# A change to a kernel

A Trainium2 kernel in raw Bass. Each change is traced through the code before it is run; then its result is given, and at the end why.

## The inputs

From the reference program:

~~~python
D_MODEL = 2048
BATCH = 1
SEQ = 256
DEPTH = 1
MIX_W = D_MODEL
GROUP_W = MIX_W // 4
HEAD_DIM = 64
CONV_A_CH = GROUP_W
CONV_A_K = 3
SWA_HEADS = GROUP_W // HEAD_DIM
SWA_KV_HEADS = 2
SWA_WINDOW = 128
SSM_D_INNER = GROUP_W
SSM_HEADDIM = 64
SSM_HEADS = SSM_D_INNER // SSM_HEADDIM
SSM_GROUPS = 2
SSM_STATE = 128
SSM_CONV_K = 4
SSM_CHUNK = 128
SSM_XBC = SSM_D_INNER + 2 * SSM_GROUPS * SSM_STATE
SB_HEADS = GROUP_W // HEAD_DIM
Q_BLOCK = 128
N_EXPERTS = 16
N_EXPERT_GROUPS = 4
EXPERTS_PER_GROUP = N_EXPERTS // N_EXPERT_GROUPS
TOPK_GROUPS = 1
TOP_K = 2
D_FF = 1024
MOE_BLOCK = 128
N_MOD = 6
EPS = 1e-6
IN_A = 3 * CONV_A_CH
IN_B = SWA_HEADS * HEAD_DIM + 2 * SWA_KV_HEADS * HEAD_DIM
IN_C = SSM_D_INNER + SSM_XBC + SSM_HEADS
IN_D = 3 * SB_HEADS * HEAD_DIM
IN_DIM = IN_A + IN_B + IN_C + IN_D
kernel_name = "hybrid_parallel_groups_adaln_moe"
_drawn_inputs = setup_inputs
def setup_inputs(seed: int = 0) -> dict:
    key = jax.random.key(seed)
    ks = jax.random.split(key, 32)
    f32 = jnp.float32
    L, D = DEPTH, D_MODEL
    def nrm(k, shape, scale):
        return jax.random.normal(k, shape, f32) * scale
    dt0 = jnp.exp(jax.random.uniform(ks[14], (L, SSM_HEADS), f32, math.log(1e-3), math.log(1e-1)))
    return {
        "x": nrm(ks[0], (BATCH, SEQ, D), 1.0),
        "c": nrm(ks[1], (BATCH, D), 1.0),
        "w_mod": nrm(ks[2], (L, D, N_MOD * D), 0.5 * D ** -0.5),
        "b_mod": nrm(ks[3], (L, N_MOD * D), 0.01),
        "norm1_g": 1.0 + nrm(ks[4], (L, D), 0.02),
        "norm2_g": 1.0 + nrm(ks[5], (L, D), 0.02),
        "w_in": nrm(ks[6], (L, D, IN_DIM), D ** -0.5),
        "w_out": nrm(ks[7], (L, MIX_W, D), MIX_W ** -0.5),
        "conv_a_w": nrm(ks[8], (L, CONV_A_K, CONV_A_CH), CONV_A_K ** -0.5),
        "gn_a": 1.0 + nrm(ks[9], (L, GROUP_W), 0.02),
        "attn_sinks": nrm(ks[10], (L, SWA_HEADS), 1.0),
        "gn_b": 1.0 + nrm(ks[11], (L, GROUP_W), 0.02),
        "ssm_conv_w": nrm(ks[12], (L, SSM_CONV_K, SSM_XBC), SSM_CONV_K ** -0.5),
        "ssm_conv_b": nrm(ks[13], (L, SSM_XBC), 0.01),
        "dt_bias": dt0 + jnp.log(-jnp.expm1(-dt0)),
        "a_log": jnp.log(jax.random.uniform(ks[15], (L, SSM_HEADS), f32, 1.0, 16.0)),
        "d_skip": 1.0 + nrm(ks[16], (L, SSM_HEADS), 0.1),
        "ssm_norm_g": 1.0 + nrm(ks[17], (L, SSM_D_INNER), 0.02),
        "gn_d": 1.0 + nrm(ks[18], (L, GROUP_W), 0.02),
        "router_w": nrm(ks[19], (D, N_EXPERTS), D ** -0.5),
        "router_bias": nrm(ks[20], (N_EXPERTS,), 0.01),
        "moe_w_gate": nrm(ks[21], (L, N_EXPERTS, D, D_FF), D ** -0.5),
        "moe_w_up": nrm(ks[22], (L, N_EXPERTS, D, D_FF), D ** -0.5),
        "moe_w_down": nrm(ks[23], (L, N_EXPERTS, D_FF, D), D_FF ** -0.5),
        "final_g": 1.0 + nrm(ks[24], (D,), 0.02),
    }
def setup_inputs(seed=0):
    import zlib
    import numpy as np
    out = dict(_drawn_inputs(seed))
    spreads = {}
    factors = {'gn_a': 35.52,
     'gn_b': 41.034,
     'ssm_conv_b': 4.682,
     'ssm_norm_g': 43.319,
     'gn_d': 33.188,
     'final_g': 8.312,
     'norm2_g': 4.732}
    for name, (base, spread) in spreads.items():
        noise = np.random.default_rng([zlib.crc32(name.encode()), seed]).standard_normal(out[name].shape)
        drawn = base * np.exp(spread * noise) if base else spread * noise
        out[name] = __import__('jax').numpy.asarray(drawn.astype(out[name].dtype))
    for name, factor in factors.items():
        out[name] = (out[name] * factor).astype(out[name].dtype)
    return out
~~~

## The kernel

This version passes the check below. Parts that the changes do not touch are left out, as marked.

~~~python
from contextlib import ExitStack
import numpy as np
import concourse.bass as bass
from concourse import mybir
F32 = mybir.dt.float32
I32 = mybir.dt.int32
ALU = mybir.AluOpType
ACT = mybir.ActivationFunctionType
AX = mybir.AxisListType.X
D = 2048
SEQ = 256
P = 128
NT = SEQ // P
KT = D // P
GW = 512
NE = 16
FF = 1024
EXPERT = D * FF
EPS = 1e-6
SLOT = 4096
NSLOT = 6
NSLOT_B = 4
XH = 64
NOVER = 4
NV = NE + NOVER
BIG = 1e30
A_B, A_C, A_X = 0, 512, 1024
B_Q, B_KV = 1536, 2048
C_Z, C_XS, C_BC, C_DT = 2304, 2816, 3328, 3840
D_Q, D_K, D_V = 3848, 4360, 4872
GROUPS = [D_Q, D_K, D_V, C_XS, C_BC, B_Q, B_KV, C_Z, A_B, A_C, A_X]
G_DQ, G_DK, G_DV, G_XS, G_BC, G_BQ, G_BKV, G_Z, G_AB, G_AC, G_AX = range(11)
STEPS = [
    ("g", 3, 0), ("D1", 0), ("g", 3, 1), ("D2", 0), ("g", 4, 0), ("D3", 0), ("D1", 1), ("g", 4, 1),
    ("D2", 1), ("g", 5, 0), ("D3", 1), ("N", 3), ("DT", 0), ("g", 5, 1), ("C0", 0), ("g", 6, 1), ("C1", 0),
    ("g", 7, 0), ("C2", 0), ("g", 7, 1), ("C1", 1), ("g", 8, 0), ("C2", 1), ("g", 8, 1), ("N", 2),
    ("g", 9, 0), ("B1", 0), ("g", 9, 1), ("B2", 0), ("g", 10, 0), ("B3", 0), ("B1", 1), ("g", 10, 1), ("B2", 1),
    ("wo", 0, 0), ("B3", 1), ("N", 0), ("wo", 1, 0), ("N", 1), ("M", 0), ("wo", 0, 1), ("M", 1),
    ("wo", 1, 1), ("wo", 2, 0), ("M", 2), ("R", 0), ("wo", 2, 1), ("R", 1), ("wo", 3, 0), ("R", 2),
    ("wo", 3, 1), ("R", 3), ("M", 3),
]
# ... lines 42 to 56 left out
def trunk(nc, x, c, w_mod, b_mod, norm1_g, norm2_g, w_in, w_out, conv_a_w, gn_a, attn_sinks, gn_b,
# ... lines 58 to 60 left out
    with ctx:
        mem = ctx.enter_context(nc.sbuf_tensor("mem", [P, 53120], F32))
        itab = ctx.enter_context(nc.sbuf_tensor("itab", [1, 64], I32))
        ps = ctx.enter_context(nc.psum_tensor("ps", [P, 4096], F32))
        def at(start, *shape):
            n = int(np.prod(shape))
            a = mem[:, start:start + n]
            if len(shape) == 2:
                a = a.rearrange("p (a b) -> p a b", b=shape[1])
            elif len(shape) == 3:
                a = a.rearrange("p (a b c) -> p a b c", b=shape[1], c=shape[2])
            return a
        def bank(b, n=1):
            return ps[:, 512 * b:512 * (b + n)]
        H1 = NSLOT * SLOT
        ACC_A, ACC_B = H1 + 4096, H1 + 8192
        REST = H1 + 12288
        X1, YT, XG, CONST = REST, REST + 4096, REST + 8192, REST + 8192 + 6144
        WC = NSLOT_B * SLOT
        WD = WC + 5120
        h1T = at(H1, KT, SEQ)
        acc = [None, at(ACC_B, 4096), at(ACC_A, 4096)]
        xtok = at(X1, NT, D)
        yT = at(YT, KT, SEQ)
        dq, dk, dv = at(X1, 4, SEQ), at(X1 + 1024, 4, SEQ), at(X1 + 2048, NT, GW)
        ab, ac, au = at(X1, 4, SEQ), at(X1 + 1024, 4, SEQ), at(X1 + 2048, 4, SEQ + 2)
        kdup = at(X1 + 3088, 2, SEQ)
# ... lines 88 to 92 left out
        vB = at(XG + 5400, NT, P)
        ACT_TILES = 7
        prod = at(YT, KT, 2 * P)
        red = at(XG + 2072, NT, 2 * P)
        diag = at(XG + 2584, NT, P)
        b1 = at(XG + 2840, 32)
        params_b = at(XG + P, P)
        params = at(XG, P)
        wo_tmp = at(XG, NT, GW)
# ... lines 102 to 120 left out
        RT = H1 + 2688
        rt = [RT]
        def route(*shape):
            a = at(rt[0], *shape)
            rt[0] += int(np.prod(shape))
            return a
# ... lines 127 to 145 left out
        def small(*shape):
            a = at(cur[0], *shape)
            cur[0] += int(np.prod(shape))
            return a
        ident, ones = small(P), small(P)
# ... lines 151 to 155 left out
        cols = small(P)
# ... lines 157 to 159 left out
        cond, mod1, a1 = small(16), small(32), small(16)
# ... lines 161 to 171 left out
        NPAR = 116
        sems = {}
        def ev(name):
            if name not in sems:
                sems[name] = ctx.enter_context(nc.semaphore(name))
            return sems[name]
        ITEMS = stream()
        where = {it: n for n, it in enumerate(ITEMS)}
        NITEMS = len(ITEMS)
        slot_full = [ev(f"slot_full{s}") for s in range(NSLOT)]
        mod_used, proj_used = ev("mod_used"), ev("proj_used")
# ... lines 183 to 185 left out
        pe_no = {it: n for n, it in enumerate(pes)}
        NFIRST = KT + KT // 2
        slot_of = [n % NSLOT if n < NFIRST else (n - NFIRST) % NSLOT_B for n in range(NITEMS)]
        def last_in(slot, before):
            return max((n for n in range(before) if slot_of[n] == slot), default=None)
        def transfers(last, slot):
            return sum(2 if ITEMS[n][0] == "cols" else 1 for n in range(last + 1) if slot_of[n] == slot)
        FILLS = [transfers(NITEMS - 1, s) for s in range(NSLOT)]
        def used(it):
            if it[0] == "cols":
                return ev("cols_summed"), it[1] + 1
            return (mod_used, mod_no[it] + 1) if it[0] == "mod" else (proj_used, pe_no[it] + 1)
        def arrived(eng, it):
            n = where[it]
            eng.wait_ge(slot_full[slot_of[n]], 16 * transfers(n, slot_of[n]))
            return at(slot_of[n] * SLOT, SLOT)
        def bcast_rows(src, n, rows=P):
            return bass.AP(src.tensor, src.offset, [[0, rows], [1, n]])
        def loop_sems(tag):
            return {n: ev(f"{tag}_{n}") for n in (
                "slot_used", "onehot_ready", "gathered", "xg_ready", "pg_transposed", "pg_ready", "silu_done",
                "hid_ready", "hid_transposed", "xg_scaled", "squared", "hidT_act", "hidT_dve", "y_ready", "combined", "added_lo", "added_hi")}
        main, over = loop_sems("main"), loop_sems("over")
        block = ctx.enter_context(nc.Block())
        @block.sync
        def _(sp):
            sp.dma_start(mem[0:16, XG:XG + P], c.rearrange("b (k p) -> (b k) p", p=P)).then_inc(ev("params_in"), 16)
            sp.dma_start(mem[16:32, XG:XG + P], norm1_g.rearrange("b (k p) -> (b k) p", p=P)).then_inc(ev("params_in"), 16)
            sp.dma_start(mem[32:44, XG:XG + P], conv_a_w.rearrange("b w (k p) -> (b w k) p", p=P)).then_inc(ev("params_in"), 16)
            sp.dma_start(mem[44:76, XG:XG + P], ssm_conv_w.rearrange("b w (k p) -> (b w k) p", p=P)).then_inc(ev("params_in"), 16)
            sp.dma_start(mem[76:84, XG:XG + P], ssm_conv_b.rearrange("b (k p) -> (b k) p", p=P)).then_inc(ev("params_in"), 16)
            for i, g in enumerate((gn_a, gn_b, ssm_norm_g, gn_d)):
                sp.dma_start(mem[84 + 4 * i:88 + 4 * i, XG:XG + P], g.rearrange("b (k p) -> (b k) p", p=P)).then_inc(ev("params_in"), 16)
            sp.dma_start(mem[100:116, XG:XG + P], norm2_g.rearrange("b (k p) -> (b k) p", p=P)).then_inc(ev("params_in"), 16)
            sp.dma_start(mem[0:32, XG + P:XG + 2 * P], b_mod[:, 0:4096].rearrange("b (k p) -> (b k) p", p=P)).then_inc(ev("params_in"), 16)
            for n, it in enumerate(ITEMS):
                slot = slot_of[n]
                if last_in(slot, n) is not None:
                    sp.wait_ge(*used(ITEMS[last_in(slot, n)]))
                dst = at(slot * SLOT, SLOT)
                if it[0] == "mod":
                    _, r, k = it
                    src = w_mod[0, k * P:(k + 1) * P, r * 4096:(r + 1) * 4096]
                elif it[0] == "cols":
                    dst = dst.rearrange("p (r m n) -> p r m n", m=2, n=P)
                    for m in range(2):
                        src = w_mod[0, :, m * D + it[1] * P:m * D + (it[1] + 1) * P]
                        sp.dma_start(dst[:, :, m, :], src.rearrange("(r p) n -> p r n", p=P))\
                          .then_inc(slot_full[slot], 16)
                    continue
                elif it[0] == "first":
                    dst = dst[:, 0:2 * 3 * GW].rearrange("p (k n) -> p k n", k=2)
                    src = w_in[0, it[1] * 2 * P:(it[1] + 1) * 2 * P, D_Q:D_Q + 3 * GW]\
                        .rearrange("(k p) n -> p k n", p=P)
                elif it[0] == "g":
                    _, g, half = it
                    if g == G_BKV:
                        dst = dst.rearrange("p (k n) -> p k n", n=256)
                        src = w_in[0, :, B_KV:B_KV + 256].rearrange("(k p) n -> p k n", p=P)
                    else:
                        dst = dst.rearrange("p (k n) -> p k n", n=512)
                        src = w_in[0, half * 1024:(half + 1) * 1024, GROUPS[g]:GROUPS[g] + 512]\
                            .rearrange("(k p) n -> p k n", p=P)
                else:
                    _, n4, half = it
                    r0 = 1024 * (1 - half)
                    dst = dst.rearrange("p (k n) -> p k n", n=512)
                    src = w_out[0, r0:r0 + 1024, n4 * 512:(n4 + 1) * 512].rearrange("(k p) n -> p k n", p=P)
                sp.dma_start(dst, src).then_inc(slot_full[slot], 16)
            def expert_chunk(j, start, sem=None, count=None):
                if sem is not None:
                    sp.wait_ge(sem, count)
                if j < 8:
                    w, first, pitch, width = (moe_w_gate, moe_w_up)[j % 2], (j // 2) * 512 * FF, FF, FF
                else:
                    w, first, pitch, width = moe_w_down, (j - 8) * 512, D, 512
                tiles = SLOT // width
                src = bass.AP(w.tensor, start + first, [[pitch, P], [P * pitch, tiles], [1, width]])
                dst = at((j % NSLOT) * SLOT, SLOT).rearrange("p (k n) -> p k n", n=width)
                sp.dma_start(dst, src).then_inc(slot_full[j % NSLOT], 16)
# ... lines 266 to 286 left out
                def first_element(at_v):
                    e = sp.value_load(itab[0:1, bass.ds(at_v, 1)], min_val=0, max_val=NE - 1)
                    return e * EXPERT, (e * 2) * (EXPERT // 2)
# ... lines 290 to 314 left out
            def select(m, op, fill, base, step, mult, name):
                nc.gpsimd.affine_select(out=m, in_=m, compare_op=op, fill=fill, base=base,
                                        pattern=[[step, m.shape[1]]], channel_multiplier=mult)\
                  .then_inc(ev(name), 1)
# ... lines 319 to 337 left out
        def _(act):
            links = [0]
            def link(ins):
                links[0] += 1
                ins.then_inc(ev("act_link"), 1)
                act.wait_ge(ev("act_link"), links[0])
# ... lines 344 to 349 left out
            def multiply_cols(k):
                w = arrived(act, ("cols", k)).rearrange("p (r n) -> p r n", n=2 * P)
                if k > 0:
                    act.wait_ge(ev("red_ready"), k)
                for r in range(ACT_TILES):
                    ins = nc.scalar.activation(prod[:, r, :], w[:, r, :], ACT.Copy, scale=cond[:, r:r + 1])
                ins.then_inc(ev("cols_multiplied"), 1)
# ... lines 357 to 373 left out
            for b in range(4):
                act.wait_ge(ev("xT"), b + 1)
                nc.scalar.activation(h1T[:, 4 * b:4 * b + 4, :], bank(2 * (b % 3), 2).rearrange("p (k n) -> p k n", n=SEQ),
                                     ACT.Copy).then_inc(ev("h1_raw"), 1)
            dest = {G_DQ: (dq, 0.125), G_DK: (dk, 1.0), G_DV: (dv, 1.0), G_XS: (xraw[:, 0:4, 3:], 1.0),
                    G_BC: (xraw[:, 4:8, 3:], 1.0), G_BQ: (bq, 0.125), G_Z: (zg, 1.0), G_AB: (ab, 1.0),
                    G_AC: (ac, 1.0)}
            for k in range(1, KT):
                multiply_cols(k)
            act.wait_ge(proj_used, KT // 2)
            for n in (G_DK, G_DQ, G_DV):
                d, sc = dest[n]
                src = bank(2 * n, 2).rearrange("p (a n) -> p a n", n=d.shape[2])
                nc.scalar.activation(d, src, ACT.Copy, scale=sc).then_inc(ev("group_out"), 1)
            for s in STEPS:
                k, n = s[0], s[1]
                if k == "g" and s[2] == 1:
                    two = bank(2 * (n % 2), 2)
                    if n == G_AX:
                        continue
                    act.wait_ge(proj_used, pe_no[s] + 1)
                    if n == G_BKV:
                        for kv in range(2):
                            for a in range(2):
                                nc.scalar.activation(kdup[64 * a:64 * a + 64, kv, :], two[64 * kv:64 * kv + 64, 0:SEQ],
                                                     ACT.Copy)
                        ins = nc.scalar.activation(vB, two[:, 512:768].rearrange("p (t n) -> p t n", n=P), ACT.Copy)
                    else:
                        if n in (G_AB, G_AC):
                            act.wait_ge(ev("D_out"), 2)
                        if n == G_Z:
                            act.wait_ge(ev("conv_done"), 1)
                        d, sc = dest[n]
                        f = ACT.Silu if n == G_Z else ACT.Copy
                        ins = nc.scalar.activation(d, two.rearrange("p (k n) -> p k n", n=SEQ), f, scale=sc)
                    ins.then_inc(ev("group_out"), 1)
                elif k == "D1":
                    act.wait_ge(ev("D_scores"), n + 1)
                    if n == 1:
                        act.wait_ge(ev("D_out"), 1)
                    nc.scalar.activation(s_a, bank(4, 2).rearrange("p (h n) -> p h n", n=SEQ), ACT.Copy)
                    nc.scalar.activation(s_b.rearrange("p (a h) n -> p a h n", a=2),
                                         bank(6, 2).rearrange("p (a h n) -> p a h n", a=2, n=P)[:, :, 0:2, :],
                                         ACT.Copy).then_inc(ev("D_scores_out"), 1)
                    act.wait_ge(ev("D_scores_out"), n + 1)
                    link(nc.scalar.activation(t_all, s_all, ACT.Abs))
# ... lines 420 to 492 left out
            def take_gathered(L, u, count):
                act.wait_ge(L["gathered"], count)
                for kt in range(KT):
                    ins = nc.scalar.activation(xg[u][:, kt, 0:P], bank(4, 4)[:, kt * P:(kt + 1) * P], ACT.Identity,
                                               scale=a2[:, kt:kt + 1], bias=sh2[:, kt:kt + 1])
                ins.then_inc(L["xg_scaled"], 1)
                act.wait_ge(L["xg_scaled"], count)
                nc.scalar.activation(xg[u][:, :, P:192], xg[u][:, :, 0:XH], ACT.Copy).then_inc(L["xg_ready"], 1)
            def final_squares(L, n):
                for q in range(4):
                    if q < 2:
                        act.wait_ge(L["added_lo"], 2 * n + q)
                    else:
                        act.wait_ge(L["added_hi"], 2 * n + q - 1)
                    for t in range(NT):
                        nc.scalar.activation(junk_f, xacc[:, t, q * 512:(q + 1) * 512], ACT.Square,
                                             accum_out=ss8[:, t, q:q + 1]).then_inc(L["squared"], 1)
                        act.wait_ge(L["squared"], NT * q + t + 1)
            def expert(L, i, u):
                take_gathered(L, 1 - u, i * 2 + (u + 2))
                act.wait_ge(L["slot_used"], i * 24 + (12 * u + 8))
                nc.scalar.activation(hid, bank(0, 2), ACT.Silu).then_inc(L["silu_done"], 1)
                act.wait_ge(L["hid_transposed"], i * 2 + (u + 1))
                src = bank(4).rearrange("p (f n) -> p f n", n=P)
                nc.scalar.activation(hidT[:, 0:4, 0:P], src, ACT.Copy)
                nc.scalar.activation(hidT[:, 0:4, P:192], src[:, :, 0:XH], ACT.Copy).then_inc(L["hidT_act"], 1)
# ... lines 519 to 525 left out
            with act.If(n_over > 0):
# ... lines 527 to 530 left out
                final_squares(over, NOVER)
            nc.scalar.activation(ssf, ss8, ACT.Copy).then_inc(ev("final_squared"), 1)
            act.wait_ge(ev("final_summed"), 1)
            nc.scalar.activation(rs3, ss, ACT.Sqrt, scale=1.0 / D, bias=eps).then_inc(ev("rms3"), 1)
        @block.tensor
        def _(pe):
            mm, tr = nc.tensor.matmul, nc.tensor.transpose
            pe.wait_ge(ev("params_in"), 176)
            pe.wait_ge(ev("ident_ready"), 1)
            tr(bank(6)[:, 0:NPAR], params[0:NPAR, :], ident[0:NPAR, 0:NPAR])
            tr(bank(6)[:, P:P + 32], params_b[0:32, :], ident[0:32, 0:32]).then_inc(ev("params_T"), 1)
            def sum_cols(k):
                pe.wait_ge(ev("red_ready"), k + 1)
                for m in range(2):
                    ins = mm(bank(6 + k % 2)[:, m:m + 1], red[:, k % 2, m * P:(m + 1) * P], ones[:, 0:1],
                             start=True, stop=True)
                ins.then_inc(ev("cols_summed"), 1)
            def first_groups(k):
                pe.wait_ge(ev("h1_ready"), k + 1)
                w = arrived(pe, ("first", k // 2))[:, 0:2 * 3 * GW].rearrange("p (k n) -> p k n", k=2)[:, k % 2, :]
                for m in range(8):
                    mm(ps[:, m * SEQ:(m + 1) * SEQ], w[:, m * P:(m + 1) * P], h1T[:, k, :],
                       start=(k == 0 and m % 2 == 0), stop=(k == KT - 1 and m % 2 == 1), skip_group_check=True)
                for t in range(NT):
                    ins = mm(bank(4 + t), h1T[:, k, t * P:(t + 1) * P], w[:, 2 * GW:3 * GW],
                             start=(k == 0), stop=(k == KT - 1))
                if k % 2 == 1:
                    ins.then_inc(proj_used, 1)
            pe.wait_ge(ev("diag_ready"), 2)
            for b in range(4):
                if b == 3:
                    pe.wait_ge(ev("h1_raw"), 1)
                for kk in range(4):
# ... lines 564 to 570 left out
            pe.wait_ge(ev("h1_raw"), 4)
            for k in range(1, KT):
                sum_cols(k)
                first_groups(k - 1)
            first_groups(KT - 1)
            def group(g, half):
                if half == 0 or g == G_BKV:
                    pe.wait_ge(ev("group_out"), g - 2 if g < 5 else g - 1)
                w = arrived(pe, ("g", g, half))
                two = bank(2 * (g % 2), 2)
                if g == G_BKV:
                    w = w.rearrange("p (k n) -> p k n", n=256)
                    kk, vv = two[:, 0:SEQ], two[:, 512:768]
                    for k in range(KT):
                        mm(kk, w[:, k, 0:P], h1T[:, k, :], start=(k == 0), stop=(k == KT - 1))
                    for t in range(NT):
                        for k in range(KT):
                            ins = mm(vv[:, t * P:(t + 1) * P], h1T[:, k, t * P:(t + 1) * P], w[:, k, P:256],
                                     start=(k == 0), stop=(k == KT - 1))
                    ins.then_inc(proj_used, 1)
                    return
                w = w.rearrange("p (k n) -> p k n", n=512)
                for kk in range(8):
                    for m in range(4):
                        k = 8 * half + kk
                        ins = mm(two[:, m * SEQ:(m + 1) * SEQ], w[:, kk, m * P:(m + 1) * P], h1T[:, k, :],
                                 start=(k == 0 and m % 2 == 0), stop=(k == KT - 1 and m % 2 == 1),
                                 skip_group_check=True)
                ins.then_inc(proj_used, 1)
            def both(n):
                return bank(n).rearrange("p (j n) -> p j n", n=P)
            def values(w_a, w_b, v, head, done):
                for j in range(2):
                    for a in range(2):
                        o = bank(7)[64 * a:64 * a + 64, j * SEQ:(j + 1) * SEQ]
                        h = head(j, a)
                        mm(o, v[:, 0, h * 64:h * 64 + 64], w_a[:, 2 * a + j, :], start=True, stop=False)
                        ins = mm(o[:, P:SEQ], v[:, 1, h * 64:h * 64 + 64], w_b[:, 2 * a + j, :],
                                 start=False, stop=True)
                ins.then_inc(ev(done), 1)
            def router(n):
                for kt in range(4 * n, 4 * n + 4):
                    for t in range(NT):
                        ins = mm(bank(6)[:, t * NE:(t + 1) * NE], xaT[:, kt, t * P:(t + 1) * P], rw[:, kt, :],
                                 start=(kt == 0 and t == 0), stop=(kt == KT - 1 and t == 1), skip_group_check=True)
                return ins
            for s in STEPS:
                k, n = s[0], s[1]
                if k == "g":
                    group(n, s[2])
                elif k == "D1":
                    pe.wait_ge(ev("group_out"), 3)
                    if n == 1:
                        pe.wait_ge(ev("D_logw"), 1)
                        pe.wait_ge(ev("D_out"), 1)
                    for j in range(2):
                        for a in range(2):
                            kT, qT = dk[64 * a:64 * a + 64, 2 * n + j, :], dq[64 * a:64 * a + 64, 2 * n + j, :]
# ... lines 629 to 766 left out
                elif k == "wo":
                    half = s[2]
                    if half == 0:
# ... lines 770 to 773 left out
                        elif n == 0:
                            pe.wait_ge(ev("group_out"), 10)
                        else:
                            pe.wait_ge(ev("x1_ready"), n - 1)
                    else:
                        pe.wait_ge(ev("N_scaled1"), 1)
                        pe.wait_ge(ev("N_scaled0"), 1)
                    w = arrived(pe, s).rearrange("p (k n) -> p k n", n=512)
                    for t in range(NT):
                        for kk in range(8):
                            kt = 8 * (1 - half) + kk
                            ins = mm(bank(2 - 2 * (n % 2) + t), yT[:, kt, t * P:(t + 1) * P], w[:, kk, :],
                                     start=(half == 0 and kk == 0), stop=(half == 1 and kk == 7))
                    ins.then_inc(proj_used, 1)
            pe.wait_ge(ev("r_sel"), 1)
            mm(bank(1)[:, 0:16], strict, chosen[:, 0, :], start=True, stop=True)
            mm(bank(1)[:, 16:32], strict, chosen[:, 1, :], start=True, stop=False)
            mm(bank(1)[:, 16:32], ones, chosen[:, 0, :], start=False, stop=True)
            mm(bank(1)[:, 32:48], ones, chosen[:, 0, :], start=True, stop=False)
            mm(bank(1)[:, 32:48], ones, chosen[:, 1, :], start=False, stop=True).then_inc(ev("r_pos"), 1)
            for _ in range(5):
                mm(bank(2), ones, x1[:, 0, 0:512], start=True, stop=True)
            def many(at_v):
                return pe.value_load(itab[0:1, bass.ds(at_v, 1)], min_val=0, max_val=1)
            def gather(L, count, flag):
                pe.wait_ge(L["onehot_ready"], count)
                def columns(w):
                    for kt in range(KT):
                        for t in range(NT):
                            ins = mm(bank(4, 4)[:, kt * P:kt * P + w], x1[:, t, kt * P:(kt + 1) * P],
                                     pos1h[:, t, 0:w], start=(t == 0), stop=(t == NT - 1))
                    ins.then_inc(L["gathered"], 1)
                with pe.If(flag > 0):
                    columns(P)
                with pe.Else():
                    columns(XH)
            def transpose_gates(L, count):
                pe.wait_ge(L["xg_ready"], count)
                for r in range(2):
                    for t in range(NT):
                        ins = tr(bank(4)[:, (2 * r + t) * P:(2 * r + t + 1) * P],
                                 gate1h[:, t, XH * r:XH * r + P], ident)
                ins.then_inc(L["pg_transposed"], 1)
            def combine(L, u, q, b):
                for h in range(2):
                    c0 = q * 512 + 256 * h
                    for t in range(NT):
                        ins = mm(bank(b + t)[:, 256 * h:256 * h + 256], pgT[u][:, 2 * h + t, :],
                                 y_sb[:, c0:c0 + 256], start=True, stop=True)
                ins.then_inc(L["combined"], 1)
# ... lines 824 to 826 left out
                def chunk(j):
                    pe.wait_ge(slot_full[j % NSLOT], i * 64 + 16 * (fills[j % NSLOT] + 2 * u + j // NSLOT + 1))
                    return at((j % NSLOT) * SLOT, SLOT)
# ... lines 830 to 850 left out
                    def products(full):
                        for f in range(8):
                            for h in range(2):
                                cs = slice(256 * h, 256 * h + 256)
                                if full:
                                    ins = mm(bank(4 + q)[:, cs], hidT[:, f, XH * h:XH * h + P], w[:, f, cs],
                                             start=(f == 0 and h == 0), stop=(f == 7 and h == 1),
                                             skip_group_check=True)
                                else:
                                    ins = mm(bank(4 + q)[XH * h:XH * h + XH, cs], hidT[:, f, 0:XH], w[:, f, cs],
                                             start=(f == 0), stop=(f == 7))
                        ins.then_inc(L["slot_used"], 1)
# ... lines 863 to 896 left out
            def last_combine(L, n):
                pe.wait_ge(L["y_ready"], 4 * n + 1)
                pe.wait_ge(L["added_hi"], 2 * n + 1)
                combine(L, 1, 3, 4)
# ... lines 901 to 921 left out
        def _(dve):
            V = nc.vector
            links = [0]
            def link(ins):
                links[0] += 1
                ins.then_inc(ev("dve_link"), 1)
                dve.wait_ge(ev("dve_link"), links[0])
            def tt(o, a, b, op):
                return V.tensor_tensor(o, a, b, op)
            def over_heads(a, n, w):
                return a.unsqueeze(1).broadcast_to([P, n, w])
            def over_cols(a, n, w):
                return a.unsqueeze(2).broadcast_to([P, n, w])
            def modulate(it):
                _, r, k = it
                w = arrived(dve, it)
                if k == 0:
                    dve.wait_ge(ev(f"bias_in{r}"), 16)
                else:
                    dve.wait_ge(mod_used, mod_no[it])
                V.scalar_tensor_tensor(acc[r], w, cond[:, k:k + 1], acc[r], ALU.mult, ALU.add).then_inc(mod_used, 1)
            V.memset(eps, EPS).then_inc(ev("eps_ready"), 1)
# ... lines 944 to 946 left out
            dve.wait_ge(ev("ident_ready"), 1)
            link(V.reciprocal(rs, rs))
            for t in range(NT):
                V.tensor_scalar(diag[:, t, :], ident, rs[:, t:t + 1], None, ALU.mult).then_inc(ev("diag_ready"), 1)
            def finish_h1(k):
                dve.wait_ge(ev("cols_summed"), k + 1)
                link(tt(mod1[:, 2 * k:2 * k + 2], bank(6 + k % 2)[:, 0:2], b1.rearrange("p (m k) -> p k m", m=2)[:, k, :],
                        ALU.add))
                link(V.scalar_tensor_tensor(a1[:, k:k + 1], mod1[:, 2 * k + 1:2 * k + 2], 1.0,
                                            cols[:, c_n1 + k:c_n1 + k + 1], ALU.add, ALU.mult))
                if k % 4 == 0:
                    dve.wait_ge(ev("h1_raw"), k // 4 + 1)
                V.tensor_scalar(h1T[:, k, :], h1T[:, k, :], a1[:, k:k + 1], mod1[:, 2 * k:2 * k + 1], ALU.mult, ALU.add)\
                 .then_inc(ev("h1_ready"), 1)
            for k in range(KT):
                w = arrived(dve, ("cols", k)).rearrange("p (r n) -> p r n", n=2 * P)
# ... lines 963 to 967 left out
                if k > 1:
                    dve.wait_ge(ev("cols_summed"), k - 1)
                V.reduce_sum(red[:, k % 2, :], prod.rearrange("p r n -> p n r"), AX).then_inc(ev("red_ready"), 1)
                if k > 0:
                    finish_h1(k - 1)
            finish_h1(KT - 1)
            strict4 = over_heads(strict, 4, P)
            for n_step, s in enumerate(STEPS):
# ... lines 976 to 979 left out
                        modulate(ITEMS[at_item])
                        at_item += 1
                if s == ("g", 10, 1):
                    dve.wait_ge(ev("group_out"), 10)
                    dve.wait_ge(proj_used, pe_no[s] + 1)
                    link(V.memset(au[:, :, 0:2], 0.0))
                    V.tensor_tensor(au[:, :, 2:], bank(0, 2).rearrange("p (k n) -> p k n", n=SEQ), ac, ALU.mult)\
                     .then_inc(ev("A_gated"), 1)
                    dve.wait_ge(ev("A_gated"), 1)
                    for w in range(3):
                        for j in range(4):
                            cf = cols[:, c_ca + 4 * w + j:c_ca + 4 * w + j + 1]
                            if w == 0:
# ... lines 993 to 1016 left out
                elif k == "DT":
# ... lines 1018 to 1022 left out
                    link(V.scalar_tensor_tensor(dt, dtv, 0.0, dtw, ALU.max, ALU.add))
                    V.scalar_tensor_tensor(da.rearrange("p (t h) -> p t h", h=8), dt.rearrange("p (t h) -> p t h", h=8),
                                           -1.0, over_heads(ea, NT, 8), ALU.mult, ALU.mult).then_inc(ev("da_ready"), 1)
                    for a in range(2):
                        V.tensor_copy(dsk[64 * a:64 * a + 64, :],
                                      dsk8.rearrange("p (j a) -> p a j", a=2)[64 * a:64 * a + 64, a, :])
                    dve.wait_ge(ev("group_out"), G_BC + 1)
                    for w in range(4):
                        for j in range(8):
                            cf = cols[:, c_cw + 8 * w + j:c_cw + 8 * w + j + 1]
                            if w == 0:
                                ins = V.tensor_scalar(xc[:, j, :], xraw[:, j, 0:SEQ], cf,
                                                      cols[:, c_cb + j:c_cb + j + 1], ALU.mult, ALU.add)
# ... lines 1036 to 1038 left out
                        if w < 3:
                            link(ins)
                    ins.then_inc(ev("conv_done"), 1)
                elif k == "C0":
                    dve.wait_ge(ev("cum_done"), 1)
# ... lines 1044 to 1115 left out
                elif k == "N":
# ... lines 1117 to 1121 left out
                    elif n == 2:
                        dve.wait_ge(ev("C_y"), 2)
                        dve.wait_ge(ev("group_out"), G_Z + 1)
                        link(tt(yg, yg, zg, ALU.mult))
                    tt(squares[n], yg, yg, ALU.mult).then_inc(ev(f"N_squares{n}"), 1)
# ... lines 1127 to 1132 left out
                elif k == "wo" and s[2] == 1:
                    dve.wait_ge(proj_used, pe_no[s] + 1)
                    dve.wait_ge(ev("M_out0"), 1)
                    dve.wait_ge(ev("x_in"), 32)
                    if n > 0:
                        dve.wait_ge(ev("x1_ready"), n)
                    c5 = slice(n * 512, (n + 1) * 512)
                    link(tt(wo_tmp, bank(2 - 2 * (n % 2), 2).rearrange("p (t n) -> p t n", n=512),
                            over_heads(gate1_b[:, c5], NT, 512), ALU.mult))
                    tt(x1[:, :, c5], x1[:, :, c5], wo_tmp, ALU.add).then_inc(ev("x1_ready"), 1)
                elif s == ("M", 1):
                    dve.wait_ge(ev("M_summed1"), 1)
                    link(V.tensor_copy(sh2, bank(7)[:, 0:16]))
                    tt(rw_sh, rw, over_cols(sh2, KT, NE), ALU.mult).then_inc(ev("rw_sh_ready"), 1)
# ... lines 1147 to 1154 left out
            def per(a):
                return over_cols(a, NT, NE)
# ... lines 1157 to 1180 left out
            def first_best(o, v, n):
                link(V.reduce_max(r1, v, AX))
                link(tt(o, v, over_cols(r1, NT, n), ALU.is_equal))
                link(tt(o, o, over_heads(wdesc[:, 0:n], NT, n), ALU.mult))
                link(V.reduce_max(r1, o, AX))
                link(tt(o, o, over_cols(r1, NT, n), ALU.is_equal))
# ... lines 1187 to 1212 left out
            def onehot(L, col):
                for t in range(NT):
                    pc = mem[:, bass.ds(col * NT + (posx_at + t), 1)]
                    gc = mem[:, bass.ds(col * NT + (gatex_at + t), 1)]
                    V.tensor_scalar(pos1h[:, t, :], iota[:, 0:P], pc, rs2[:, t:t + 1], ALU.is_equal, ALU.mult)
                    ins = V.tensor_scalar(gate1h[:, t, :], iota, pc, gc, ALU.is_equal, ALU.mult)
                ins.then_inc(L["onehot_ready"], 1)
            def take_gates(L, u, count):
                dve.wait_ge(L["pg_transposed"], count)
                V.tensor_copy(pgT[u], bank(4).rearrange("p (r n) -> p r n", n=P)).then_inc(L["pg_ready"], 1)
            def add_combined(L, q, b, sem, count):
                dve.wait_ge(L["combined"], count)
                xq = xacc[:, :, q * 512:(q + 1) * 512]
                tt(xq, xq, bank(b, 2).rearrange("p (t n) -> p t n", n=512), ALU.add).then_inc(L[sem], 1)
# ... lines 1227 to 1244 left out
            def start_pass(L, first):
                V.memset(hid, 0.0).then_inc(L["hid_ready"], 1)
                V.memset(pgT[1], 0.0).then_inc(L["added_lo"], 1)
                V.memset(y_sb[:, 0:1024], 0.0).then_inc(L["added_hi"], 1)
                V.memset(y_sb[:, 1024:D], 0.0).then_inc(L["y_ready"], 1)
                onehot(L, first)
# ... lines 1251 to 1261 left out
            def pick(o, table):
                link(tt(ovt, ovm, over_heads(table, NOVER, NE), ALU.mult))
                link(V.reduce_sum(o, ovt, AX))
# ... lines 1265 to 1304 left out
_INS = ["x", "c", "w_mod", "b_mod", "norm1_g", "norm2_g", "w_in", "w_out", "conv_a_w", "gn_a", "attn_sinks",
        "gn_b", "ssm_conv_w", "ssm_conv_b", "dt_bias", "a_log", "d_skip", "ssm_norm_g", "gn_d", "router_w",
        "router_bias", "moe_w_gate", "moe_w_up", "moe_w_down", "final_g"]
def kernel(**inputs):
# ... lines 1309 to 1314 left out
    for name in _INS:
        a = _np.ascontiguousarray(inputs[name])
        arrays[f"in_{name}"] = a
        args.append(nc.dram_tensor(f"in_{name}", a.shape, _mybir.dt.from_np(a.dtype), kind="ExternalInput").ap())
    out = nc.dram_tensor("out_0", (1, SEQ, D), F32, kind="ExternalOutput").ap()
# ... lines 1320 to 1323 left out
~~~

## The check

Each version is built for the chip and then run in the instruction-level simulator with its race detector on. The run must end, and the outputs must be finite and agree with the reference within bounds. A version can fail by a data race, a semaphore race, a deadlock, NaN or inf, wrong values, a read of memory that it has not written, or a refusal by the build. The simulator fills memory that was never written with NaN and refuses most reads of bytes that still belong to an earlier tile. The race detector takes semaphore waits and drains, with what follows from them, as order. Queue order serves between TensorE's matmuls and transposes, except in the row-tile case below; on another engine it does not order a compute instruction's write after an earlier compute instruction's read, whatever the distance. It also counts as data races, when nothing orders them, two engines on one PSUM bank and 32-partition quadrant, reads included; two matmuls from different row tiles of one tiling mode into one bank and quadrant; and two Pool instructions in which different Q7 cores both read or both write the same 16 partitions, the cores being counted from each operand's start partition. A wait on an engine's compute instruction covers its earlier compute instructions. Most reads of SBUF or PSUM bytes last written under another tensor's name are refused, padding included.

## Change 1, to the kernel above

~~~diff
--- before.py
+++ after.py
@@ -28,11 +28,12 @@
 B_Q, B_KV = 1536, 2048
 C_Z, C_XS, C_BC, C_DT = 2304, 2816, 3328, 3840
 D_Q, D_K, D_V = 3848, 4360, 4872
+FIRSTW = 3 * GW + 2 * P
 GROUPS = [D_Q, D_K, D_V, C_XS, C_BC, B_Q, B_KV, C_Z, A_B, A_C, A_X]
 G_DQ, G_DK, G_DV, G_XS, G_BC, G_BQ, G_BKV, G_Z, G_AB, G_AC, G_AX = range(11)
 STEPS = [
     ("g", 3, 0), ("D1", 0), ("g", 3, 1), ("D2", 0), ("g", 4, 0), ("D3", 0), ("D1", 1), ("g", 4, 1),
-    ("D2", 1), ("g", 5, 0), ("D3", 1), ("N", 3), ("DT", 0), ("g", 5, 1), ("C0", 0), ("g", 6, 1), ("C1", 0),
+    ("D2", 1), ("g", 5, 0), ("D3", 1), ("N", 3), ("DT", 0), ("g", 5, 1), ("C0", 0), ("C1", 0),
     ("g", 7, 0), ("C2", 0), ("g", 7, 1), ("C1", 1), ("g", 8, 0), ("C2", 1), ("g", 8, 1), ("N", 2),
     ("g", 9, 0), ("B1", 0), ("g", 9, 1), ("B2", 0), ("g", 10, 0), ("B3", 0), ("B1", 1), ("g", 10, 1), ("B2", 1),
     ("wo", 0, 0), ("B3", 1), ("N", 0), ("wo", 1, 0), ("N", 1), ("M", 0), ("wo", 0, 1), ("M", 1),
@@ -189,7 +190,7 @@
         def last_in(slot, before):
             return max((n for n in range(before) if slot_of[n] == slot), default=None)
         def transfers(last, slot):
-            return sum(2 if ITEMS[n][0] == "cols" else 1 for n in range(last + 1) if slot_of[n] == slot)
+            return sum(2 if n < NFIRST else 1 for n in range(last + 1) if slot_of[n] == slot)
         FILLS = [transfers(NITEMS - 1, s) for s in range(NSLOT)]
         def used(it):
             if it[0] == "cols":
@@ -199,6 +200,8 @@
             n = where[it]
             eng.wait_ge(slot_full[slot_of[n]], 16 * transfers(n, slot_of[n]))
             return at(slot_of[n] * SLOT, SLOT)
+        def pair(g):
+            return 2 if g in (G_XS, G_BQ, G_AB, G_AX) else 0
         def bcast_rows(src, n, rows=P):
             return bass.AP(src.tensor, src.offset, [[0, rows], [1, n]])
         def loop_sems(tag):
@@ -234,18 +237,16 @@
                           .then_inc(slot_full[slot], 16)
                     continue
                 elif it[0] == "first":
-                    dst = dst[:, 0:2 * 3 * GW].rearrange("p (k n) -> p k n", k=2)
-                    src = w_in[0, it[1] * 2 * P:(it[1] + 1) * 2 * P, D_Q:D_Q + 3 * GW]\
-                        .rearrange("(k p) n -> p k n", p=P)
+                    rows = w_in[0, it[1] * 2 * P:(it[1] + 1) * 2 * P, :].rearrange("(k p) n -> p k n", p=P)
+                    dst = dst[:, 0:2 * FIRSTW].rearrange("p (k n) -> p k n", k=2)
+                    sp.dma_start(dst[:, :, 0:3 * GW], rows[:, :, D_Q:D_Q + 3 * GW]).then_inc(slot_full[slot], 16)
+                    sp.dma_start(dst[:, :, 3 * GW:], rows[:, :, B_KV:B_KV + 2 * P]).then_inc(slot_full[slot], 16)
+                    continue
                 elif it[0] == "g":
                     _, g, half = it
-                    if g == G_BKV:
-                        dst = dst.rearrange("p (k n) -> p k n", n=256)
-                        src = w_in[0, :, B_KV:B_KV + 256].rearrange("(k p) n -> p k n", p=P)
-                    else:
-                        dst = dst.rearrange("p (k n) -> p k n", n=512)
-                        src = w_in[0, half * 1024:(half + 1) * 1024, GROUPS[g]:GROUPS[g] + 512]\
-                            .rearrange("(k p) n -> p k n", p=P)
+                    dst = dst.rearrange("p (k n) -> p k n", n=512)
+                    src = w_in[0, half * 1024:(half + 1) * 1024, GROUPS[g]:GROUPS[g] + 512]\
+                        .rearrange("(k p) n -> p k n", p=P)
                 else:
                     _, n4, half = it
                     r0 = 1024 * (1 - half)
@@ -385,28 +386,26 @@
                 d, sc = dest[n]
                 src = bank(2 * n, 2).rearrange("p (a n) -> p a n", n=d.shape[2])
                 nc.scalar.activation(d, src, ACT.Copy, scale=sc).then_inc(ev("group_out"), 1)
+            for kv in range(2):
+                for a in range(2):
+                    nc.scalar.activation(kdup[64 * a:64 * a + 64, kv, :], bank(7)[64 * kv:64 * kv + 64, 0:SEQ], ACT.Copy)
+            nc.scalar.activation(vB, bank(7)[:, SEQ:].rearrange("p (t n) -> p t n", n=P), ACT.Copy)\
+              .then_inc(ev("group_out"), 1)
             for s in STEPS:
                 k, n = s[0], s[1]
                 if k == "g" and s[2] == 1:
-                    two = bank(2 * (n % 2), 2)
+                    two = bank(pair(n), 2)
                     if n == G_AX:
                         continue
                     act.wait_ge(proj_used, pe_no[s] + 1)
-                    if n == G_BKV:
-                        for kv in range(2):
-                            for a in range(2):
-                                nc.scalar.activation(kdup[64 * a:64 * a + 64, kv, :], two[64 * kv:64 * kv + 64, 0:SEQ],
-                                                     ACT.Copy)
-                        ins = nc.scalar.activation(vB, two[:, 512:768].rearrange("p (t n) -> p t n", n=P), ACT.Copy)
-                    else:
-                        if n in (G_AB, G_AC):
-                            act.wait_ge(ev("D_out"), 2)
-                        if n == G_Z:
-                            act.wait_ge(ev("conv_done"), 1)
-                        d, sc = dest[n]
-                        f = ACT.Silu if n == G_Z else ACT.Copy
-                        ins = nc.scalar.activation(d, two.rearrange("p (k n) -> p k n", n=SEQ), f, scale=sc)
-                    ins.then_inc(ev("group_out"), 1)
+                    if n in (G_AB, G_AC):
+                        act.wait_ge(ev("D_out"), 2)
+                    if n == G_Z:
+                        act.wait_ge(ev("conv_done"), 1)
+                    d, sc = dest[n]
+                    f = ACT.Silu if n == G_Z else ACT.Copy
+                    nc.scalar.activation(d, two.rearrange("p (k n) -> p k n", n=SEQ), f, scale=sc)\
+                      .then_inc(ev("group_out"), 1)
                 elif k == "D1":
                     act.wait_ge(ev("D_scores"), n + 1)
                     if n == 1:
@@ -541,19 +540,26 @@
             tr(bank(6)[:, P:P + 32], params_b[0:32, :], ident[0:32, 0:32]).then_inc(ev("params_T"), 1)
             def sum_cols(k):
                 pe.wait_ge(ev("red_ready"), k + 1)
+                if k > 0:
+                    pe.wait_ge(ev("h1_ready"), k)
                 for m in range(2):
-                    ins = mm(bank(6 + k % 2)[:, m:m + 1], red[:, k % 2, m * P:(m + 1) * P], ones[:, 0:1],
+                    ins = mm(bank(6)[:, m:m + 1], red[:, k % 2, m * P:(m + 1) * P], ones[:, 0:1],
                              start=True, stop=True)
                 ins.then_inc(ev("cols_summed"), 1)
             def first_groups(k):
                 pe.wait_ge(ev("h1_ready"), k + 1)
-                w = arrived(pe, ("first", k // 2))[:, 0:2 * 3 * GW].rearrange("p (k n) -> p k n", k=2)[:, k % 2, :]
+                w = arrived(pe, ("first", k // 2))[:, 0:2 * FIRSTW].rearrange("p (k n) -> p k n", k=2)[:, k % 2, :]
                 for m in range(8):
                     mm(ps[:, m * SEQ:(m + 1) * SEQ], w[:, m * P:(m + 1) * P], h1T[:, k, :],
                        start=(k == 0 and m % 2 == 0), stop=(k == KT - 1 and m % 2 == 1), skip_group_check=True)
                 for t in range(NT):
                     ins = mm(bank(4 + t), h1T[:, k, t * P:(t + 1) * P], w[:, 2 * GW:3 * GW],
                              start=(k == 0), stop=(k == KT - 1))
+                mm(bank(7)[:, 0:SEQ], w[:, 3 * GW:3 * GW + P], h1T[:, k, :], start=(k == 0), stop=False,
+                   skip_group_check=True)
+                for t in range(NT):
+                    ins = mm(bank(7)[:, SEQ + t * P:SEQ + (t + 1) * P], h1T[:, k, t * P:(t + 1) * P],
+                             w[:, 3 * GW + P:], start=False, stop=(k == KT - 1), skip_group_check=True)
                 if k % 2 == 1:
                     ins.then_inc(proj_used, 1)
             pe.wait_ge(ev("diag_ready"), 2)
@@ -574,21 +580,10 @@
                 first_groups(k - 1)
             first_groups(KT - 1)
             def group(g, half):
-                if half == 0 or g == G_BKV:
-                    pe.wait_ge(ev("group_out"), g - 2 if g < 5 else g - 1)
+                if half == 0:
+                    pe.wait_ge(ev("group_out"), {G_XS: 1, G_BC: 2, G_BQ: 5, G_Z: 6, G_AB: 7, G_AC: 8, G_AX: 9}[g])
                 w = arrived(pe, ("g", g, half))
-                two = bank(2 * (g % 2), 2)
-                if g == G_BKV:
-                    w = w.rearrange("p (k n) -> p k n", n=256)
-                    kk, vv = two[:, 0:SEQ], two[:, 512:768]
-                    for k in range(KT):
-                        mm(kk, w[:, k, 0:P], h1T[:, k, :], start=(k == 0), stop=(k == KT - 1))
-                    for t in range(NT):
-                        for k in range(KT):
-                            ins = mm(vv[:, t * P:(t + 1) * P], h1T[:, k, t * P:(t + 1) * P], w[:, k, P:256],
-                                     start=(k == 0), stop=(k == KT - 1))
-                    ins.then_inc(proj_used, 1)
-                    return
+                two = bank(pair(g), 2)
                 w = w.rearrange("p (k n) -> p k n", n=512)
                 for kk in range(8):
                     for m in range(4):
@@ -619,7 +614,7 @@
                 if k == "g":
                     group(n, s[2])
                 elif k == "D1":
-                    pe.wait_ge(ev("group_out"), 3)
+                    pe.wait_ge(ev("group_out"), 4)
                     if n == 1:
                         pe.wait_ge(ev("D_logw"), 1)
                         pe.wait_ge(ev("D_out"), 1)
@@ -782,7 +777,7 @@
                     for t in range(NT):
                         for kk in range(8):
                             kt = 8 * (1 - half) + kk
-                            ins = mm(bank(2 - 2 * (n % 2) + t), yT[:, kt, t * P:(t + 1) * P], w[:, kk, :],
+                            ins = mm(bank(2 * (n % 2) + t), yT[:, kt, t * P:(t + 1) * P], w[:, kk, :],
                                      start=(half == 0 and kk == 0), stop=(half == 1 and kk == 7))
                     ins.then_inc(proj_used, 1)
             pe.wait_ge(ev("r_sel"), 1)
@@ -950,7 +945,7 @@
                 V.tensor_scalar(diag[:, t, :], ident, rs[:, t:t + 1], None, ALU.mult).then_inc(ev("diag_ready"), 1)
             def finish_h1(k):
                 dve.wait_ge(ev("cols_summed"), k + 1)
-                link(tt(mod1[:, 2 * k:2 * k + 2], bank(6 + k % 2)[:, 0:2], b1.rearrange("p (m k) -> p k m", m=2)[:, k, :],
+                link(tt(mod1[:, 2 * k:2 * k + 2], bank(6)[:, 0:2], b1.rearrange("p (m k) -> p k m", m=2)[:, k, :],
                         ALU.add))
                 link(V.scalar_tensor_tensor(a1[:, k:k + 1], mod1[:, 2 * k + 1:2 * k + 2], 1.0,
                                             cols[:, c_n1 + k:c_n1 + k + 1], ALU.add, ALU.mult))
@@ -983,7 +978,7 @@
                     dve.wait_ge(ev("group_out"), 10)
                     dve.wait_ge(proj_used, pe_no[s] + 1)
                     link(V.memset(au[:, :, 0:2], 0.0))
-                    V.tensor_tensor(au[:, :, 2:], bank(0, 2).rearrange("p (k n) -> p k n", n=SEQ), ac, ALU.mult)\
+                    V.tensor_tensor(au[:, :, 2:], bank(pair(G_AX), 2).rearrange("p (k n) -> p k n", n=SEQ), ac, ALU.mult)\
                      .then_inc(ev("A_gated"), 1)
                     dve.wait_ge(ev("A_gated"), 1)
                     for w in range(3):
@@ -1026,7 +1021,7 @@
                     for a in range(2):
                         V.tensor_copy(dsk[64 * a:64 * a + 64, :],
                                       dsk8.rearrange("p (j a) -> p a j", a=2)[64 * a:64 * a + 64, a, :])
-                    dve.wait_ge(ev("group_out"), G_BC + 1)
+                    dve.wait_ge(ev("group_out"), 6)
                     for w in range(4):
                         for j in range(8):
                             cf = cols[:, c_cw + 8 * w + j:c_cw + 8 * w + j + 1]
@@ -1137,7 +1132,7 @@
                     if n > 0:
                         dve.wait_ge(ev("x1_ready"), n)
                     c5 = slice(n * 512, (n + 1) * 512)
-                    link(tt(wo_tmp, bank(2 - 2 * (n % 2), 2).rearrange("p (t n) -> p t n", n=512),
+                    link(tt(wo_tmp, bank(2 * (n % 2), 2).rearrange("p (t n) -> p t n", n=512),
                             over_heads(gate1_b[:, c5], NT, 512), ALU.mult))
                     tt(x1[:, :, c5], x1[:, :, c5], wo_tmp, ALU.add).then_inc(ev("x1_ready"), 1)
                 elif s == ("M", 1):
~~~

### Trace

1. Hunks in order.
- `FIRSTW` = 1536 + 256 = 1792.
- `STEPS` loses `("g", 6, 1)`.
- `transfers` counts 2 for every item below `NFIRST` = 24 (`slot_full`).
- `pair(g)` gives bank 2 for XS, BQ, AB, AX and bank 0 otherwise.
- Sync: a "first" item is two DMAs, the second the `B_KV` columns; the `G_BKV` load goes.
- ScalarE: `kdup` and `vB` are copied from bank 7 straight after DK, DQ, DV, with a `group_out` increment; the in-loop branch goes.
- `sum_cols` uses bank 6 only and waits on `h1_ready`; `first_groups` adds three matmuls into bank 7.
- `group` takes its waits from a table and uses `pair`.
- D1 waits for `group_out` 4.
- "wo" banks become `2 * (n % 2)` on TensorE and VectorE.
- `finish_h1` reads bank 6; the AX read uses banks 2-3; DT waits for `group_out` 6.

2. Slot fill. Two rows of 1792 make 3584 floats, inside `SLOT` = 4096. Columns 2048 to 2303 lie inside `w_in`. The first 24 items are 16 "cols" and 8 "first" items, each now two DMAs of 16, which matches `2 if n < NFIRST`. `stream` is left out. In `first_groups`, `w[:, 3 * GW:3 * GW + P]` is 128 key columns and `w[:, 3 * GW + P:]` is 128 value columns.

3. Bank 6 shared by all `sum_cols`. Can `sum_cols(k)` overwrite columns 0:2 before `finish_h1(k - 1)` reads them? It waits `h1_ready >= k`, incremented by the last instruction of `finish_h1(k - 1)`, after the linked read. Can that wait cycle? VectorE issues reduce k, then `finish_h1(k - 1)`, which needs `cols_summed >= k`, given by `sum_cols(k - 1)`. For k = 1 that is `sum_cols(0)`, for k = 15 `sum_cols(14)`, both earlier on TensorE. No cycle forms.

4. Accumulation in bank 7. At k = 0 the key matmul has `start=True`. The Trainium skill, "PSUM — Partial Sum Buffer", states that such a matmul clears the written-bits of the whole bank on the quadrants it writes, here all four. The value matmuls at columns 256:384 and 384:512 have `start=False`, find clear bits and overwrite. From k = 1 to 15 all three add. No other writer touches bank 7 in that loop, since `sum_cols` has left it. `proj_used` now rides on the last bank 7 matmul, so ScalarE's `act.wait_ge(proj_used, KT // 2)` covers the new reads of bank 7.

5. `group_out` values. Old: DK 1, DQ 2, DV 3, XS 4, BC 5, BQ 6, BKV 7, Z 8, AB 9, AC 10. New: DK 1, DQ 2, DV 3, BKV 4, XS 5, BC 6, BQ 7, Z 8, AB 9, AC 10. From Z on they agree, so `G_Z + 1` = 8 and the waits for 10 still mean the same. DT's 6 is BC.

6. Bank reuse in `group`.
- XS writes banks 2-3, last read by the DK copy (`bank(2 * 1, 2)`), and waits for 1.
- BC writes 0-1, last read by DQ, waits for 2.
- BQ writes 2-3 after XS, waits for 5.
- Z writes 0-1 after BC, waits for 6.
- AB writes 2-3 after BQ, waits for 7.
- AC writes 0-1 after Z, waits for 8.
- AX writes 2-3 after AB, waits for 9.

Each wait names the copy that last read the pair. D1 writes banks 4 to 7 and waits for 4, which covers the bank 7 copies. "wo" 0 writes banks 0-1, last read by the AC copy, and waits for 10. "wo" 1 writes banks 2-3, read by VectorE up to `A_gated`; its wait is among lines 770 to 773, left out.

7. Earlier write of `vB`. `vB` is `XG + 5400`, 256 floats. The printed early users of XG end at `b1`, `XG + 2872`, below it. Lines 88 to 92 and 102 to 120 are left out, so other overlaps cannot be formed.

8. Earlier write of `kdup`. It lies at `X1 + 3088`, 2 × 256 floats, so 3088 to 3599. `dv` is 2048 to 3071 and `au` is 4 × 258 = 1032 floats from 2048, ending at 3079; neither overlaps. `xtok = at(X1, NT, D)` spans 0 to 4095 and does overlap. Are the early readers of `xtok` finished? `first_groups(15)` needs `h1_ready` 16, which follows `h1_raw` 4, the last copy of the transposed tiles. The TensorE work on `xtok` precedes that, and `proj_used` 8 follows it. Is `kdup` overwritten before B1? The printed X1 writers before B1 are `ab` and `ac`, at 0 to 2047. VectorE's "wo" step waits for `x_in` 32, which points to a later reload; its issuing line is left out, and the B steps still stand at their old place in `STEPS`.

9. Neighbours on ScalarE. The four `kdup` copies write partitions 0-63 or 64-127 of row kv, all disjoint, and `vB` is disjoint from them. They only read PSUM. The increment on the `vB` copy covers the earlier four. Reading partitions 64-127 and writing 0-63 keeps both operands within a 64-partition range starting on a quadrant, in fp32.

10. Waits removed with the `G_BKV` blocks. TensorE loses `group_out >= 5` at `("g", 6, 1)`, between C0 and C1; in the old numbering that was BC, and `("g", 5, 0)` now waits for 5 (XS). Does TensorE reach the C steps without BC's copy? The C steps consume `xc`, which VectorE writes after its wait for 6, and `("g", 7, 0)` waits for 6 as well. ScalarE loses a `proj_used` wait on the removed item; each later group has its own.

A shift also appears at `("g", 7, 0)`: it waited for 6, then meaning BQ, and still waits for 6, now meaning BC. `("g", 8, 0)` waits for 7 and restores BQ before B1. Left-out waits in lines 629 to 766 with a value of 4 to 7 would change meaning; for the B steps, `("g", 9, 0)` has already waited for 8 on TensorE.

11. Slot rotation. Removing one item shifts `slot_of` for later items, and `last_in`, `used`, `pe_no` and `FILLS` are all computed from `ITEMS`. Two DMAs on one `slot_full` semaphore are waited for at their full sum, and the next fill waits on `used`. The counts stay consistent.

12. Weighing. Every printed wait matches the renumbered `group_out`, and the bank 6 and bank 7 uses are ordered. No printed line gives a certain fault. The remaining exposure is a data race in left-out code: the "wo" 1 write of banks 2-3, C or M steps that use banks 0 to 3 under the new parity, or a buffer over `vB`. The riskiest access is D1's write of bank 7 against the new ScalarE copies, closed by `pe.wait_ge(ev("group_out"), 4)`. The forecast is a pass, with a data race as the likeliest alternative.

Verdict before the run: it passes the check (chance of passing: 66 in 100).

### Result

The version passed the check.

## Why change 1 passed

A near version failed with a data race:

~~~text
PsumBankConflict: PSUM bank conflict (core 0): PE WRITE(ps) and the earlier Activation READ(ps) both use PSUM bank 7, partitions 0-31, and nothing orders them: the earlier instruction is Activation instruction #140 and engine PE is only synchronized with Activation instructions through #135.
Prior Instruction I-896 : ACT Activation out=[dt.float32@mem_set+50456:[[53120, 128], [1, 256]]] in=[dt.float32@ps_set+3840:[[4096, 128], [1, 256]], 0, 1, 0] func=ActivationFunctionType.Copy  update:S[group_out]++1
[cut]
~~~

From that version to this one:

~~~diff
--- before.py
+++ after.py
@@ -615,5 +615,5 @@
                     group(n, s[2])
                 elif k == "D1":
-                    pe.wait_ge(ev("group_out"), 3)
+                    pe.wait_ge(ev("group_out"), 4)
                     if n == 1:
                         pe.wait_ge(ev("D_logw"), 1)
~~~

The tightest place is PSUM bank 7. The change makes `first_groups` accumulate the `B_KV` keys and values there, and ScalarE empties it with four `kdup` copies and one `vB` copy, issued after the DK, DQ and DV copies. Those three bring `group_out` to 3; the `vB` copy makes it 4. D1's scores occupy banks 4 to 7, as ScalarE's reads of `bank(4, 2)` and `bank(6, 2)` show, so D1 needs `pe.wait_ge(ev("group_out"), 4)`.

The near version kept 3. Its message names the earlier access as an Activation copy with `S[group_out]++1`, reading `ps_set+3840` = 7 × 512 + 256, which is `bank(7)[:, SEQ:]`, the `vB` copy. It is Activation instruction #140, and PE is synchronized only through #135. The gap of five matches four `kdup` copies plus `vB`, so #135 is the DV copy. The PE write is cut from the message and is likely a D1 matmul. In the old kernel 3 sufficed because the DV copy, reading banks 4-5, was the last group copy before D1.

The rule comes from the message and agrees with the Trainium skill, "PSUM — Partial Sum Buffer": two engines on one bank and quadrant at once raise a collision error, and colliding reads return wrong data. Behaviour on a chip: not run.

The trace in hindsight. Steps 5, 6 and 12 decided it: the renumbering put BKV at 4, and D1's wait for 4 was named as the line closing bank 7, where the near version failed.

Steps 2, 7, 8, 10 and 11 rested partly on left-out lines (`stream`, buffers near `vB`, the `x_in` reload, the C and B waits), as did step 6 for the "wo" 1 wait. D1's banks were inferred from ScalarE's reads. The pass settles those doubts for the simulator's check only: no race on banks 2-3, under the new parity, or over `vB` and `kdup`.

To carry over. When a change inserts an increment earlier into a counting semaphore's sequence, check every wait on that semaphore whose counted increment has changed its number, and renumber it if its value no longer reaches the increments it needs. For each later write into a PSUM bank that the moved copies read, check that its wait value, or that of an earlier wait on its engine, reaches the last of those copies.
